# A change to a kernel

A Trainium2 kernel in Tile. Each change is traced through the code before it is run; then its result is given, and at the end why.

## The inputs

From the reference program:

~~~python
D_MODEL = 2048
BATCH = 1
SEQ = 256
DEPTH = 2
NSA_HEADS = 8
NSA_KV_HEADS = 2
NSA_HEAD_DIM = 64
NSA_GROUP = NSA_HEADS // NSA_KV_HEADS
NSA_WIDTH = NSA_HEADS * NSA_HEAD_DIM
NSA_KV_WIDTH = NSA_KV_HEADS * NSA_HEAD_DIM
CMP_LEN = 32
CMP_STRIDE = 16
CMP_HIDDEN = 256
SLC_BLOCK = 64
SLC_TOPK = 16
WINDOW = 512
Q_BLOCK = 128
ROPE_THETA = 500000.0
ROPE_DIMS = NSA_HEAD_DIM // 4
S5_WIDTH = 512
S5_GROUP_CH = 16
S5_GROUPS = S5_WIDTH // S5_GROUP_CH
S5_STATE = 64
GDN_HEADS = 8
GDN_HEAD_DIM = 128
GDN_WIDTH = GDN_HEADS * GDN_HEAD_DIM
GDN_CONV = 4
GDN_CHUNK = 64
MIX_WIDTH = NSA_WIDTH + S5_WIDTH + GDN_WIDTH
D_FF = 5504
FFN_CONV = 3
EPS = 1e-6
NEG_BIG = -1e30
IN_SPLITS = (NSA_WIDTH,) + (NSA_KV_WIDTH,) * 6 + (3 * NSA_HEADS, S5_WIDTH, 3 * GDN_WIDTH, GDN_WIDTH, GDN_HEADS, GDN_HEADS)
IN_COLS = sum(IN_SPLITS)
kernel_name = 'hymba_nsa_s5_gdn_convffn'
~~~

The reference program's inputs, by name, type and shape:

~~~text
x: float32 [1, 256, 2048]
attn_norm: float32 [2, 2048]
w_in: float32 [2, 2048, 5928]
nsa_q_norm: float32 [2, 64]
nsa_kc_norm: float32 [2, 64]
nsa_ks_norm: float32 [2, 64]
nsa_kw_norm: float32 [2, 64]
cmp_pe: float32 [2, 32, 64]
cmp_k_w1: float32 [2, 32, 64, 256]
cmp_k_w2: float32 [2, 256, 64]
cmp_v_w1: float32 [2, 32, 64, 256]
cmp_v_w2: float32 [2, 256, 64]
nsa_out_norm: float32 [2, 512]
s5_lam_re: float32 [2, 32, 64]
s5_lam_im: float32 [2, 32, 64]
s5_log_dt: float32 [2, 32]
s5_b_re: float32 [2, 32, 64, 16]
s5_b_im: float32 [2, 32, 64, 16]
s5_c_re: float32 [2, 32, 16, 64]
s5_c_im: float32 [2, 32, 16, 64]
s5_d: float32 [2, 512]
s5_w_glu: float32 [2, 512, 512]
s5_out_norm: float32 [2, 512]
gdn_conv: float32 [2, 4, 3072]
gdn_a_log: float32 [2, 8]
gdn_dt_bias: float32 [2, 8]
gdn_norm: float32 [2, 128]
w_out: float32 [2, 2048, 2048]
ffn_norm: float32 [2, 2048]
ffn_w_in: float32 [2, 2048, 11008]
ffn_conv: float32 [2, 3, 11008]
ffn_conv_b: float32 [2, 11008]
ffn_w_out: float32 [2, 5504, 2048]
~~~

## The kernel

This version passes the check below. Parts that the changes do not touch are left out, as marked.

~~~python
import numpy as np
import concourse.bass as bass
import concourse.tile as tile
from concourse import mybir
F32 = mybir.dt.float32
F32R = mybir.dt.float32r
BF16 = mybir.dt.bfloat16
AF = mybir.ActivationFunctionType
OP = mybir.AluOpType
AX = mybir.AxisListType
PSUM = bass.MemoryType.PSUM
DEPTH = 2
D = 2048
T = 256
KT = D // 128
FF = 5504
NF = FF // 128
EPS = 1e-6
# ... lines 19 to 25 stand in the diff
LEVELS = (32, 64, 128)
C_Q, C_KC, C_VC, C_KS, C_VS, C_KW, C_VW = 0, 512, 640, 768, 896, 1024, 1152
C_NG, C_U, C_QKV, C_Z, C_A, C_B = 1280, 1304, 1816, 4888, 5912, 5920
def _cut(kts, n):
    kts = list(kts)
    m = -(-len(kts) // n)
    q, r = divmod(len(kts), m)
    out, at = [], 0
    for i in range(m):
# ... lines 35 to 38 left out
def _gemm_parts(kts):
    return _cut(kts, 8)
def _weights():
    u = []
    for i, (a, b) in enumerate(XS_KT):
        u.append((("xs", i), (b - a) * 296))
    def cols(*keys):
        for c in keys:
            for i, p in enumerate(_gemm_parts(range(KT))):
# ... lines 48 to 63 stand in the diff
        for c in range(16):
            for i, p in enumerate(_gemm_parts(ks)):
                u.append((("wo", o, c, i), len(p) * 128))
    for hf, fs in enumerate(HALVES):
        for f in fs:
            for s in "gu":
                for i, p in enumerate(_gemm_parts(range(KT))):
                    u.append((("f" + s, f, i), len(p) * 128))
        for c in range(16):
            for i, p in enumerate(_gemm_parts(fs)):
                u.append((("fo", hf, c, i), len(p) * 128))
    off, at = {}, 0
# ... lines 76 to 79 left out
def _pack_weights(inp, l, off, total):
    out = np.empty(total, np.float32)
    def put(key, a):
        o, n = off[key]
        out[o:o + 128 * n].reshape(128, n)[...] = a.reshape(128, n)
    w = inp["w_in"][l].reshape(KT, 128, -1).transpose(1, 0, 2)
    xs = np.r_[C_VS:C_VS + 128, C_VW:C_VW + 128, C_NG:C_NG + 24, C_A:C_A + 8, C_B:C_B + 8]
    for i, (a, b) in enumerate(XS_KT):
        put(("xs", i), w[:, a:b, xs])
    heads = np.arange(64)
    def cols(key, idx, src, kts):
        for i, p in enumerate(_gemm_parts(kts)):
            put(key + (i,), src[:, p][:, :, idx])
    r = np.arange(128)
    for nm, c in (("kc", C_KC), ("vc", C_VC), ("ks", C_KS), ("kw", C_KW)):
        cols((nm,), slice(c, c + 128), w, range(KT))
    for g in range(4):
        cols(("q", g), np.r_[C_Q + 64 * g + heads, C_Q + 64 * (4 + g) + heads], w, range(KT))
        cols(("u", g), slice(C_U + 128 * g, C_U + 128 * g + 128), w, range(KT))
# ... lines 99 to 108 stand in the diff
    for c in range(2):
        for i in range(8):
            put(("z", c, i), w[:, 2 * i:2 * i + 2, C_Z + 512 * c:C_Z + 512 * c + 512])
    wo = inp["w_out"][l]
    perm = np.concatenate([np.r_[64 * g + heads, 64 * (4 + g) + heads] for g in range(4)] + [np.arange(512, D)])
    wo = wo[perm].reshape(KT, 128, D).transpose(1, 0, 2)
    for o, ks in enumerate(OUT_KT):
        for c in range(16):
            cols(("wo", o, c), slice(128 * c, 128 * c + 128), wo, ks)
    wi = inp["ffn_w_in"][l].reshape(KT, 128, 2 * FF).transpose(1, 0, 2)
    wf = inp["ffn_w_out"][l].reshape(NF, 128, D).transpose(1, 0, 2)
    for hf, fs in enumerate(HALVES):
        for f in fs:
            cols(("fg", f), slice(128 * f, 128 * f + 128), wi, range(KT))
            cols(("fu", f), slice(FF + 128 * f, FF + 128 * f + 128), wi, range(KT))
        for c in range(16):
            cols(("fo", hf, c), slice(128 * c, 128 * c + 128), wf, fs)
    return out
def _place(items):
    off, at = {}, 0
# ... lines 129 to 131 left out
    return off, np.ascontiguousarray(np.concatenate([a for _, a in items], axis=1), dtype=np.float32)
def _constants():
    f = np.float32
    p = np.arange(128)
    col, row = p[None, :], p[:, None]
    it = []
    it.append(("ident", np.eye(128, dtype=f)))
    it.append(("mgt", (row > col).astype(f)))
    it.append(("mle", (row <= col).astype(f)))
    it.append(("ones", np.ones((128, 128), f)))
    it.append(("blk2", (row // 64 == np.arange(2)[None, :]).astype(f) / f(64)))
    perm = np.zeros((128, 128), f)
    for b in (0, 64):
        for d in range(8):
            perm[b + d + 8, b + d] = -1
            perm[b + d, b + d + 8] = 1
    it.append(("perm", perm))
    half = 8
    inv = (f(500000.0) ** (-np.arange(half, dtype=f) / f(half))).astype(f)
    def rope(pos):
        ang = pos.astype(f)[None, :] * inv[:, None]
        c, s = np.ones((128, len(pos)), f), np.zeros((128, len(pos)), f)
        for b in (0, 64):
            for o in (0, 8):
                c[b + o:b + o + 8] = np.cos(ang)
                s[b + o:b + o + 8] = np.sin(ang)
        return c, s
    c, s = rope(np.arange(T))
    it += [("rc", c), ("rs", s)]
    c, s = rope(16 * np.arange(16) + 16)
    it += [("kcc", c), ("kcs", s)]
    n = np.arange(16)
# ... lines 164 to 173 stand in the diff
    it.append(("eyeb", np.broadcast_to(np.eye(BASE, dtype=f).reshape(1, -1), (128, BASE * BASE))))
    it.append(("mneg", np.where(col > row, NEG, 0).astype(f)))
    it.append(("mhalf", np.full((128, 16), -0.5, f)))
    it.append(("phalf", np.full((128, 4), 0.5, f)))
    it.append(("euler", np.full((128, 16), np.e, f)))
    return _place(it)
def _params(inp, l):
    def colsof(a, n):
        return a.reshape(n, 128).T
    def rowsof(a):
        return np.broadcast_to(a.reshape(1, -1), (128, a.size))
    def twice(a):
        return np.concatenate([a, a]).reshape(128, 1)
    it = [("an", colsof(inp["attn_norm"][l], 16))]
    for nm in ("q", "kc", "ks", "kw"):
        it.append(("g" + nm, twice(inp[f"nsa_{nm}_norm"][l])))
    it.append(("gno", inp["nsa_out_norm"][l].reshape(2, 4, 64).transpose(0, 2, 1).reshape(128, 4)))
    it.append(("gso", colsof(inp["s5_out_norm"][l], 4)))
    it.append(("sd", colsof(inp["s5_d"][l], 4)))
    it.append(("gcv", inp["gdn_conv"][l].reshape(4, 24, 128).transpose(2, 1, 0).reshape(128, 96)))
    it.append(("alog", rowsof(inp["gdn_a_log"][l])))
    it.append(("dtb", rowsof(inp["gdn_dt_bias"][l])))
    it.append(("gdnn", rowsof(inp["gdn_norm"][l])))
    ft = [("fn", colsof(inp["ffn_norm"][l], 16))]
    ft.append(("fcv", inp["ffn_conv"][l].reshape(3, 86, 128).transpose(2, 1, 0).reshape(128, 258)))
    ft.append(("fcb", colsof(inp["ffn_conv_b"][l], 86)))
    def state(a):
        return a.reshape(16, 2, 64).transpose(1, 2, 0).reshape(128, 16)
    it.append(("lre", state(inp["s5_lam_re"][l])))
    it.append(("lim", state(inp["s5_lam_im"][l])))
    it.append(("ldt", state(np.broadcast_to(inp["s5_log_dt"][l][:, None], (32, 64)))))
    it.append(("pe", inp["cmp_pe"][l].reshape(2, 16, 64).transpose(0, 2, 1).reshape(128, 16)))
    for nm in "kv":
        it.append((f"w2{nm}", inp[f"cmp_{nm}_w2"][l].reshape(2, 128, 64).transpose(1, 0, 2).reshape(128, 128)))
    off, out = {}, {}
    for nm, items in (("parm", it), ("parf", ft)):
        o, out[nm] = _place(items)
        off.update({k: (nm,) + v for k, v in o.items()})
    return off, out
def _s5_mats(inp, l):
    out = np.zeros((4, 2, 64, 16, 2, 16), np.float32)
    for i, nm in enumerate(("b_re", "b_im", "c_re", "c_im")):
        a = inp["s5_" + nm][l]
        a = a.transpose(1, 0, 2) if i < 2 else a.transpose(2, 0, 1)
        a = a.reshape(64, 16, 2, 16)
        for gp in range(2):
            out[i, gp, :, :, gp] = a[:, :, gp]
    return np.ascontiguousarray(out.reshape(4, 128, 512).transpose(1, 0, 2))
class _K:
# ... lines 223 to 226 left out
    def c(self, name):
        a, b = self.coff[name]
        return self.cst[:, a:b]
    def p(self, name, j=None, n=1):
        which, a, b = self.poff[name]
        par = getattr(self, which)
        return par[:, a:b] if j is None else par[:, a + j:a + j + n]
# ... lines 234 to 236 left out
    def mm(self, out, lhsT, rhs, start=True, stop=True):
        self.nc.tensor.matmul(out, lhsT, rhs, start=start, stop=stop)
    def mps(self, tag="m"):
        return self.psm.tile([128, 512], F32, name="mps" + tag, tag=tag, bufs=1 if tag == "m" else 2)
# ... lines 241 to 244 left out
        ps = self.mps("h")
# ... lines 246 to 250 left out
        nc.gpsimd.tensor_tensor(r, t, self.c("mhalf")[:, 0:2], OP.pow)
        return t, r
    def spread(self, r):
        ps = self.mps("h")
# ... lines 255 to 260 left out
    def load(self, key):
        o, n = self.woff[key]
        w = self.ap[f"w{self.l}"]
        raw = self.wp.tile([128, 1024], F32, name="raw", tag="raw", bufs=3)
        self.nc.sync.dma_start(raw[:, :n], bass.AP(tensor=w.tensor, offset=o, ap=[[n, 128], [1, n]]))
        return raw, n
    def weight(self, key):
        raw, n = self.load(key)
# ... lines 269 to 272 left out
    def product(self, key, kts, xh, xl):
        ps = self.psg.tile([128, 512], F32, name="gps", tag="g")[:, 0:256]
        parts = _gemm_parts(kts)
        n, i = len(list(kts)), 0
        for j, part in enumerate(parts):
            hi, lo = self.weight(key + (j,))
            for m, k in enumerate(part):
                h, o = hi[:, 128 * m:128 * m + 128], lo[:, 128 * m:128 * m + 128]
                self.mm(ps, h, xh[k], start=(i == 0), stop=False)
                self.mm(ps, h, xl[k], start=False, stop=False)
                self.mm(ps, o, xh[k], start=False, stop=(i == n - 1))
                i += 1
        return ps
    def product_tok(self, units, xh, xl, n, after=lambda i: None):
        ps = [self.psg.tile([128, 512], F32, name="gps", tag="g")[:, 0:n] for _ in range(2)]
        for i, (key, a, b) in enumerate(units):
            hi, lo = self.weight(key)
            for k in range(a, b):
                h, o = hi[:, (k - a) * n:(k - a + 1) * n], lo[:, (k - a) * n:(k - a + 1) * n]
                for t in range(2):
                    s = slice(128 * t, 128 * t + 128)
                    self.mm(ps[t], xh[k][:, s], h, start=(k == 0), stop=False)
                    self.mm(ps[t], xh[k][:, s], o, start=False, stop=False)
                    self.mm(ps[t], xl[k][:, s], h, start=False, stop=(k == KT - 1))
            after(i)
        return ps
    def xparts(self, gain):
        nc = self.nc
        xh, xl = [], []
# ... lines 302 to 308 left out
    def slot(self, name, dt=F32):
        return self.kp.tile([128, T], dt, name=name, tag="slot")
# ... lines 311 to 317 left out
        s = self.xp.tile([128, T], F32, name="sq", tag="sq", bufs=1)
# ... lines 319 to 333 left out
    def norm(self, acc):
        t, r = self.tokstat(acc, 1.0 / D, EPS)
        ps = self.spread(r)
        R = self.xp.tile([128, T], F32, name="R", tag="R", bufs=1)
        self.nc.scalar.activation(out=R, in_=ps[:, 0:256], func=AF.Copy)
        return t, r, R
    def conv(self, ps, R, tap, n, bias, pool, name):
# ... lines 341 to 345 left out
        if bias is None:
            nc.scalar.activation(out=a, in_=p, func=AF.Identity, scale=tap(n - 1))
        else:
            nc.scalar.activation(out=a, in_=p, func=AF.Identity, scale=tap(n - 1), bias=bias)
# ... lines 350 to 352 left out
    def ffn(self, last):
        nc, tc = self.nc, self.tc
        xh, xl = self.xparts("fn")
        _, _, R = self.norm(self.acc)
        with tc.tile_pool(name="ffn", bufs=2, reuse_waits="tile") as fp, \
                tc.tile_pool(name="ffg", bufs=23, reuse_waits="tile") as gp:
            for hf, fs in enumerate(HALVES):
                gh, gl = {}, {}
                for f in fs:
                    out = []
                    for s, j in (("g", f), ("u", NF + f)):
                        ps = self.product(("f" + s, f), range(KT), xh, xl)
                        out.append(self.conv(ps, R, lambda i: self.p("fcv", 3 * j + i), 3,
                                             self.p("fcb", j), fp, "cva" + s))
                    sg = fp.tile([128, T], F32, name="sg", tag="sg")
                    nc.scalar.activation(out=sg, in_=out[0], func=AF.Silu)
                    g = fp.tile([128, T], F32, name="gg", tag="gg")
# ... lines 370 to 375 left out
                for c in range(16):
                    ps = self.product(("fo", hf, c), fs, gh, gl)
# ... lines 378 to 380 left out
    def out_proj(self, o, xh, xl):
        nc = self.nc
        if o:
            self.acc = self.squares()
        for c in range(16):
            ps = self.product(("wo", o, c), OUT_KT[o], xh, xl)
            nc.vector.tensor_tensor(self.x[c], ps, self.x[c], OP.add)
            if o:
                self.add_square(self.acc, c)
    def later(self, *fs):
        self.queue.extend(fs)
    def step(self, n=1):
        for _ in range(min(n, len(self.queue))):
            self.queue.pop(0)()
    def pool(self, name, bufs, side="left", **k):
        p = self.tc.tile_pool(name=name, bufs=bufs, side=side, reuse_waits="tile", **k)
        return p, p.__enter__()
    def close(self, p):
        p.__exit__(None, None, None)
    def mixers(self, xh, xl, kept):
        nc, tc = self.nc, self.tc
        mx = self.mx
        self.queue = []
        self.er, self.r, self.R = self.norm(self.acc)
        self.og = mx.tile([128, 2, 1024], F32, name="og")
        self.so = mx.tile([128, 4, T], F32, name="so")
        self.vns = mx.tile([128, 2, 256], F32, name="vns")
        self.gates = mx.tile([128, 2, 24], F32, name="gates")
        self.gg = mx.tile([128, 2, 8], F32, name="gg_")
        self.beta = mx.tile([128, 2, 8], F32, name="beta")
# ... lines 411 to 461 stand in the diff
                if k < 4:
                    self.split_to(mh[k], ml[k], self.no[:, k, :])
                elif k < 8:
                    self.split_to(mh[k], ml[k], self.so[:, k - 4, :])
                else:
                    pt = self.psg.tile([128, 512], F32, name="gps", tag="g")[:, 0:256]
                    for a in range(2):
# ... lines 469 to 477 stand in the diff
        self.close(gdn)
    def small_columns(self, ps):
        nc = self.nc
        lg = self.small([2, 40], "lg")
        for a in range(2):
            r = self.r[:, a:a + 1]
            nc.scalar.activation(out=self.vns[:, a, :], in_=ps[a][:, 0:256], func=AF.Identity, scale=r)
            nc.vector.tensor_scalar(lg[:, a, :], ps[a][:, 256:296], r, None, OP.mult)
        th = self.small([2, 24], "th")
        nc.scalar.activation(out=th, in_=lg[:, :, 0:24], func=AF.Tanh, scale=0.5)
        nc.vector.tensor_scalar(self.gates, th, 0.5, 0.5, OP.mult, OP.add)
        tb = self.small([2, 8], "tb")
        nc.scalar.activation(out=tb, in_=lg[:, :, 32:40], func=AF.Tanh, scale=0.5)
        nc.vector.tensor_scalar(self.beta, tb, 0.5, 0.5, OP.mult, OP.add)
        xa = self.small([2, 8], "xa")
        dtb = self.p("dtb").rearrange("p (o h) -> p o h", o=1).to_broadcast([128, 2, 8])
# ... lines 494 to 498 left out
        nc.gpsimd.tensor_tensor(e, eu, na, OP.pow)
# ... lines 500 to 512 left out
        nc.gpsimd.tensor_tensor(ea, self.c("euler")[:, 0:8], self.p("alog"), OP.pow)
        eab = ea.rearrange("p (o h) -> p o h", o=1).to_broadcast([128, 2, 8])
        nc.vector.scalar_tensor_tensor(self.gg, s, -1.0, eab, OP.mult, OP.mult)
    def windows(self, nm, raw):
        nc = self.nc
        t2 = self.ns.tile([128, 2, T], F32, name="t2" + nm)
        for kv in range(2):
            src = raw[64 * kv:64 * kv + 64, :]
            nc.gpsimd.dma_start(t2[0:64, kv, 0:240], src[:, 0:240])
            nc.gpsimd.dma_start(t2[64:128, kv, 0:240], src[:, 16:256])
            nc.vector.tensor_copy(t2[:, kv, 240:256], self.p("pe"))
        setattr(self, "t2" + nm, t2)
# ... lines 525 to 578 stand in the diff
        a = pool.tile(shape, F32, name=name + "a")
        nc.scalar.activation(out=x, in_=src, func=AF.Copy)
        nc.scalar.activation(out=a, in_=src, func=AF.Square)
        nc.vector.tensor_scalar(a, a, 0.044715, 1.0, OP.mult, OP.add)
        nc.vector.tensor_tensor(a, a, x, OP.mult)
        nc.scalar.activation(out=a, in_=a, func=AF.Tanh, scale=float(np.sqrt(2.0 / np.pi)))
        flat = out if len(out.shape) == 2 else out.rearrange("p a b -> p (a b)")
        nc.vector.scalar_tensor_tensor(flat, a, 1.0, x, OP.add, OP.mult)
    def rope(self, x, n, pool):
        nc = self.nc
        for j in range(0, n, 2):
            rp = self.mps("h")
            self.mm(rp, self.c("perm"), x[:, j:j + 2, :].rearrange("p a t -> p (a t)"))
            t = pool.tile([128, 2, T], F32, name="rt", tag="rt", bufs=2)
            bc = lambda a: a.rearrange("p (o t) -> p o t", o=1).to_broadcast([128, 2, T])
            nc.vector.tensor_tensor(t, rp.rearrange("p (a t) -> p a t", a=2), bc(self.c("rs")), OP.mult)
            nc.gpsimd.tensor_tensor(x[:, j:j + 2, :], x[:, j:j + 2, :], bc(self.c("rc")), OP.mult)
            nc.vector.tensor_tensor(x[:, j:j + 2, :], x[:, j:j + 2, :], t, OP.add)
    def nsa_keys(self, ks, kw):
        nc = self.nc
        self.kk = kk = self.ns.tile([128, 2, T], F32, name="kk")
        st = self.mps("h")
        for j, k in enumerate((ks, kw)):
            sq = self.slot("ksq")
            nc.scalar.activation(out=sq, in_=k, func=AF.Square)
            for a in range(2):
                self.mm(st[:, 4 * j + 2 * a:4 * j + 2 * a + 2], sq[:, 128 * a:128 * a + 128], self.c("blk2"))
        f = self.ns.tile([128, 2, 2, 2], F32, name="kf")
        ff = f.rearrange("p j a k -> p (j a k)")
        nc.vector.tensor_scalar(ff, st[:, 0:8], EPS, None, OP.add)
        nc.gpsimd.tensor_tensor(ff, ff, self.c("mhalf")[:, 0:8], OP.pow)
        fp = self.mps("h")
        for j in range(2):
            for a in range(2):
                o = 256 * j + 128 * a
                for kv in range(2):
                    self.mm(fp[64 * kv:64 * kv + 64, o:o + 128], f[:, j, a, kv:kv + 1].to_broadcast([128, 64]),
                            self.c("ident"))
        for j, (k, g) in enumerate(((ks, "gks"), (kw, "gkw"))):
            nc.vector.scalar_tensor_tensor(kk[:, j, :], k, self.p(g), fp[:, 256 * j:256 * j + 256], OP.mult, OP.mult)
        self.rope(kk, 2, self.ns)
    def nsa_queries_begin(self):
        self.qg = self.ns.tile([128, 4, T], F32, name="qg")
        self.qr = self.qg
        self.qst = self.small([2, 4, 2], "qst")
    def nsa_query(self, g, ps):
        nc = self.nc
        sq = self.slot("qsq")
        nc.scalar.activation(out=sq, in_=ps, func=AF.Square)
        nc.scalar.activation(out=self.qg[:, g, :], in_=ps, func=AF.Identity, scale=self.p("gq"))
        st = self.mps("h")
        for a in range(2):
            self.mm(st[:, 2 * a:2 * a + 2], sq[:, 128 * a:128 * a + 128], self.c("blk2"))
        nc.vector.tensor_copy(self.qst[:, :, g, :], st[:, 0:4].rearrange("p (a k) -> p a k", a=2))
    def nsa_attend(self):
        nc, ns = self.nc, self.ns
        self.rope(self.qg, 4, ns)
        sc = self.small([2, 4, 2], "qsc")
        q16 = lambda t: t.rearrange("p a g k -> p (a g k)")
        eq = self.small([2], "eq")
        nc.vector.tensor_scalar(eq, self.er, EPS, None, OP.mult)
        for a in range(2):
            v = lambda t: t[:, a].rearrange("p g k -> p (g k)")
            nc.vector.tensor_scalar(v(sc), v(self.qst), eq[:, a:a + 1], None, OP.add)
        nc.gpsimd.tensor_tensor(q16(sc), q16(sc), self.c("mhalf"), OP.pow)
        nc.vector.tensor_scalar(q16(sc), q16(sc), 0.125, None, OP.mult)
        cs = [self.mps("h")[:, 0:128].rearrange("p (a g n) -> p a g n", a=2, g=4) for _ in range(2)]
        for kv in range(2):
            r = slice(64 * kv, 64 * kv + 64)
            for a in range(2):
                for g in range(4):
                    self.mm(cs[kv][:, a, g, 0:15], self.qr[r, g, 128 * a:128 * a + 128], self.kcm[r, 0:15])
        pc = ns.tile([128, 2, 8, 15], F32, name="pc")
        for a in range(2):
            big = [128, 8, 15]
            up = lambda t: t.rearrange("p (h o) -> p h o", o=1).to_broadcast(big)
            msk = lambda nm: self.c(nm)[:, 16 * a:16 * a + 15].rearrange("p (o n) -> p o n", o=1).to_broadcast(big)
            w = pc[:, a]
            for kv in range(2):
                nc.vector.tensor_tensor(w[:, 4 * kv:4 * kv + 4], cs[kv][:, a, :, 0:15],
                                        sc[:, a, :, kv:kv + 1].to_broadcast([128, 4, 15]), OP.mult)
            nc.vector.tensor_tensor(w, w, msk("cadd"), OP.add)
            m = self.small([8], "cm")
            nc.vector.tensor_reduce(m, w, AX.X, OP.max)
            nc.vector.tensor_tensor(w, w, up(m), OP.subtract)
            nc.scalar.activation(out=w, in_=w, func=AF.Exp)
            nc.vector.tensor_tensor(w, w, msk("cmul"), OP.mult)
            nc.vector.tensor_reduce(m, w, AX.X, OP.add)
            nc.vector.tensor_scalar(m, m, 1e-30, None, OP.max)
            nc.vector.reciprocal(m, m)
# ... lines 669 to 676 stand in the diff
            for kv in range(2):
                ct = self.mps("s")
                for g in range(4):
                    nc.tensor.transpose(ct[0:15, 128 * g:128 * g + 128], pc[:, a, 4 * kv + g, :], self.c("ident"))
                t = ns.tile([128, 512], F32, name="pt", tag="pt", bufs=3)
                nc.scalar.activation(out=t[0:15, :], in_=ct[0:15, :], func=AF.Copy)
                cts.append(t)
            for r, t in zip(halves, cts):
                self.mm(O[r, :], self.vcm[0:15, r], t[0:15, :], start=True, stop=False)
            P = []
            for kv, r in enumerate(halves):
                for g in range(4):
                    sp = self.mps("h")
                    s = sp[:, 0:2 * nk].rearrange("p (b k) -> p b k", b=2)
                    self.mm(s, self.qr[r, g, 128 * a:128 * a + 128], self.kk[r, :, 0:nk], start=True, stop=False)
                    self.mm(s[:, :, 128 * a:128 * a + 128], self.identb,
                            self.mnegb.rearrange("p (o k) -> p o k", o=1).to_broadcast([128, 2, 128]),
                            start=False, stop=True)
                    scal = sc[:, a, g, kv:kv + 1]
# ... lines 696 to 698 left out
                    p = ns.tile([128, 2, T], F32, name="pp", tag="pp", bufs=8)
                    ls = self.small([2], "ls")
                    for b in range(2):
                        nc.scalar.activation(out=p[:, b, 0:nk], in_=s[:, b, :], func=AF.Exp, scale=scal,
                                             bias=mx[:, b:b + 1], accum_out=ls[:, b:b + 1])
                    nc.vector.reciprocal(ls, ls)
                    h = 4 * kv + g
# ... lines 706 to 709 left out
            for b in range(2):
                for kt in range(a + 1):
                    pts = []
                    for kv in range(2):
                        tp = self.mps("s")
                        for g in range(4):
                            nc.tensor.transpose(tp[:, 128 * g:128 * g + 128],
                                                P[4 * kv + g][:, b, 128 * kt:128 * kt + 128], self.c("ident"))
                        t = ns.tile([128, 512], F32, name="pt", tag="pt", bufs=3)
                        if kv:
                            nc.vector.tensor_copy(t, tp)
                        else:
                            nc.scalar.activation(out=t, in_=tp, func=AF.Copy)
                        pts.append(t)
                    for kv, r in enumerate(halves):
                        self.mm(O[r, :], self.vns[:, kt, 128 * b + 64 * kv:128 * b + 64 * kv + 64], pts[kv],
                                start=False, stop=(b == 1 and kt == a))
            sq = ns.tile([128, 512], F32, name="osq", tag="rt", bufs=2)
            nc.scalar.activation(out=sq, in_=O, func=AF.Square)
            nc.vector.tensor_tensor(sq[:, 0:256], sq[:, 0:256], sq[:, 256:512], OP.add)
            nc.vector.tensor_tensor(sq[:, 0:128], sq[:, 0:128], sq[:, 128:256], OP.add)
            st = self.mps("s")
            self.mm(st[:, 0:1], sq[:, 0:128], self.c("ones")[:, 0:1])
            f = self.small([1], "of")
            nc.vector.tensor_scalar(f, st[:, 0:1], 1.0 / 512, EPS, OP.mult, OP.add)
            nc.gpsimd.tensor_tensor(f, f, self.c("mhalf")[:, 0:1], OP.pow)
            fp = self.mps("s")
            self.mm(fp[:, 0:128], f.to_broadcast([128, 128]), self.c("ident"))
            fs = ns.tile([128, 128], F32, name="ofs", tag="ofs", bufs=2)
            nc.scalar.activation(out=fs, in_=fp[:, 0:128], func=AF.Copy)
# ... lines 740 to 742 left out
    def s5t(self, dt=F32):
        return self.s5.tile([128, 512], dt, name="s5tmp", tag="s5tmp", bufs=4)
    def s5_tables(self):
        nc = self.nc
        s5 = self.s5
# ... lines 748 to 755 left out
        st = lambda n: self.sm.tile([128, 16], F32, name="s5" + n, tag="s5" + n, bufs=1)
# ... lines 757 to 814 left out
        pc, pq = cs, sn
        n = 1
        t2 = st("t2")
        while n < SCAN:
            m = 512 // n if n > 32 else 16
            for a in range(0, 16, m):
                b = a + m
                t_ = self.s5t()[:, 0:m * n].rearrange("p (q t) -> p q t", q=m)
                C, S = tb[:, 0, a:b, 0:n], tb[:, 1, a:b, 0:n]
# ... lines 824 to 838 left out
            pc, pq = nc_, ns_
# ... lines 840 to 842 left out
    def s5_tile(self, ct):
        xs = {}
        for q in range(4):
            self.later(lambda q=q: xs.__setitem__(q, self.s5_pair(ct, q)))
        self.later(lambda: self.s5_out(ct, xs))
    def s5_pair(self, ct, q):
        nc, s5 = self.nc, self.s5
# ... lines 850 to 866 left out
        for c in range(NS):
# ... lines 868 to 870 left out
            if c < NS - 1:
# ... lines 872 to 874 left out
                pc, pq = self.pend[0][:, pr:pr + 1], self.pend[1][:, pr:pr + 1]
# ... lines 876 to 887 left out
    def s5_out(self, ct, xs):
        nc, s5 = self.nc, self.s5
# ... lines 890 to 902 left out
    def s5_finish(self):
        nc, s5 = self.nc, self.s5
        gh, gl, w = [], [], []
        st = {}
        def parts():
            for ct in range(4):
                ho = s5.tile([128, 512], F32R, name="tX", tag="tX", bufs=5)
                h, o = ho[:, 0:256], ho[:, 256:512]
                self.split_to(h, o, self.so[:, ct, :])
                gh.append(h)
                gl.append(o)
        def gate(ct):
            if ct == 0:
                w.extend(self.weight(("glu", i)) for i in range(2))
                st["acc"] = s5.tile([128, T], F32, name="s5acc")
            acc = st["acc"]
            ps = self.mps()[:, 0:256]
            for k in range(4):
                o = 512 * (k % 2) + 128 * ct
                hi, lo = w[k // 2][0][:, o:o + 128], w[k // 2][1][:, o:o + 128]
                self.mm(ps, hi, gh[k], start=(k == 0), stop=False)
                self.mm(ps, hi, gl[k], start=False, stop=False)
                self.mm(ps, lo, gh[k], start=False, stop=(k == 3))
            t = s5.tile([128, T], F32, name="s5t", tag="s5y")
            nc.scalar.activation(out=t, in_=ps, func=AF.Tanh, scale=0.25)
            y = self.so[:, ct, :]
            nc.vector.scalar_tensor_tensor(y, t, 1.0, y, OP.add, OP.mult)
            if ct == 0:
                nc.scalar.activation(out=acc, in_=y, func=AF.Square)
            else:
                q = s5.tile([128, T], F32, name="s5q", tag="s5a")
                nc.scalar.activation(out=q, in_=y, func=AF.Square)
                nc.gpsimd.tensor_tensor(acc, acc, q, OP.add)
        def norm():
            _, r = self.tokstat(st["acc"], 1.0 / 512, 16 * EPS)
            fp = self.spread(r)
            for ct in range(4):
                y = self.so[:, ct, :]
                nc.vector.scalar_tensor_tensor(y, y, self.p("gso", ct), fp[:, 0:256], OP.mult, OP.mult)
        self.later(parts, lambda: [gate(ct) for ct in range(4)], norm)
# ... lines 943 to 955 left out
    def gdn_head(self, h):
# ... lines 957 to 962 left out
        g1, g2 = self.gg[:, 0, h:h + 1], self.gg[:, 1, h:h + 1]
# ... lines 964 to 981 left out
        S = self.small([2], "gS")
        for a, p_ in enumerate((pa, pb)):
            j = gd.tile([128, 128], F32, name="junk", tag="junk", bufs=1)
            nc.vector.scalar_tensor_tensor(j, p_[:, 0:128], 1.0, self.c("ident"), OP.mult, OP.mult,
                                           accum_out=S[:, a:a + 1])
# ... lines 987 to 999 left out
        vp = self.mps("h")
        for a in range(2):
            nc.tensor.transpose(vp[:, 128 * a:128 * a + 128], self.vt[:, 128 * a:128 * a + 128], self.c("ident"))
        for a in range(2):
            nc.scalar.activation(out=self.vb[:, e, a, :], in_=vp[:, 128 * a:128 * a + 128], func=AF.Identity,
                                 scale=sk[:, a:a + 1])
        qs = self.slot("qs")
        nc.scalar.activation(out=qs, in_=kq[1], func=AF.Square)
        sp = self.mps("h")
# ... lines 1009 to 1013 left out
    def gdn_solve(self, h0):
        nc, gd = self.nc, self.gd
        nq, vb, fe = self.nq, self.vb, self.fe
        ident = self.c("ident")
        diag = bass.AP(tensor=nq.tensor, offset=nq.offset, ap=[nq.ap[0], [768, 2], [512, 2], [1, 128]])
        tl = lambda n: gd.tile([128, 512], F32, name=n, tag=n)
        at = lambda t, j: t[:, 128 * j:128 * j + 128]
# ... lines 1021 to 1083 left out
        nc.gpsimd.tensor_tensor(f, f, self.c("mhalf")[:, 0:4], OP.pow)
# ... lines 1085 to 1089 left out
    def gdn_gate(self, c, ps):
        nc, gd = self.nc, self.gd
        gn = self.p("gdnn").rearrange("p (o d) -> p o d", o=1).to_broadcast([128, 4, 128])
        for a in range(2):
            zr = self.zr[:, a:a + 1]
            t = gd.tile([128, 512], F32, name="zt", tag="gw", bufs=1)
            nc.scalar.activation(out=t, in_=ps[a], func=AF.Tanh, scale=zr)
            nc.vector.scalar_tensor_tensor(t, t, 1.0, ps[a], OP.add, OP.mult)
            nc.vector.scalar_tensor_tensor(self.og[:, a, 512 * c:512 * c + 512].rearrange("p (h d) -> p h d", h=4),
                                           t.rearrange("p (h d) -> p h d", h=4), zr, gn, OP.mult, OP.mult)
    def run(self):
        nc, tc = self.nc, self.tc
        pool = lambda name, bufs, **k: tc.tile_pool(name=name, bufs=bufs, **k)
        with pool("const", 1) as cp, pool("par", 1) as self.pp, pool("w", 3) as self.wp, \
# ... lines 1104 to 1108 left out
            kept = self.ap["x"]
# ... lines 1110 to 1115 left out
            nc.vector.tensor_copy(self.identb, self.c("ident"))
            nc.vector.tensor_copy(self.mnegb, self.c("mneg"))
            parts = self.xparts("an")
# ... lines 1119 to 1124 left out
            for l in range(self.depth):
# ... lines 1126 to 1136 left out
                else:
                    kept = dr.tile([128, KT, T], F32, name=f"kept{l}")
                    for k in range(KT):
                        nc.sync.dma_start(kept[:, k, :], self.x[k])
                    parts = self.xparts("an")
    def residual(self, src):
        self.x = [self.slot("x") for k in range(KT)]
        for k in range(KT):
            self.nc.sync.dma_start(self.x[k], src[:, k, :])
    def params(self, name):
        a = self.ap[f"{name}{self.l}"]
        t = self.pp.tile([128, a.shape[1]], F32, name=name, tag=name)
        self.nc.scalar.dma_start(t, a)
        return t
def _arrays(inputs, depth=DEPTH):
    inp = {k: np.asarray(v) for k, v in inputs.items()}
# ... lines 1153 to 1174 left out
~~~

## The check

Each version is built for the chip and then run in the instruction-level simulator with its race detector on. The run must end, and the outputs must be finite and agree with the reference within bounds. A version can fail by a data race, a semaphore race, a deadlock, NaN or inf, wrong values, a read of memory that it has not written, or a refusal by the build. The simulator fills memory that was never written with NaN and refuses most reads of bytes that still belong to an earlier tile. Tile gives a tile its slot at its first write; tiles of one tag take their slots in the order in which the code first writes them, while other ready work may be reordered; a deadlock over slots is found when the kernel is built.

## Change 1, to the kernel above

~~~diff
--- before.py
+++ after.py
@@ -19,7 +19,9 @@
 NEG = -1e30
 HALVES = (range(0, 22), range(22, 43))
 XS_KT = ((0, 3), (3, 6), (6, 9), (9, 12), (12, 14), (14, 16))
-OUT_KT = (list(range(14)), [14, 15])
+OUT_KT = (list(range(4, 14)), [14, 15, 0, 1, 2, 3])
+ORDER = ("xs u0 u1 u2 u3 S( h0 z0 h1 g0 h2 h3 g2 z1 h4 h5 g4 S) N( kc vc ks kw key h6 cmp h7 g6 q0 q1 q2 q3 att a0 a1 "
+         "res p0 o0 p1 o1 N)").split()
 SCAN = 128
 NS = T // SCAN
 BASE = 16
@@ -48,16 +50,19 @@
                 u.append((c + (i,), len(p) * 128))
     def head(h):
         cols(("gq", h), ("gk", h), ("gv", h))
-    cols(("kc",), ("vc",), ("ks",), ("kw",), *[("q", g) for g in range(4)])
-    for s in "kv":
-        for i in range(4):
-            u.append((("w1" + s, i), 4 * 256))
-    cols(*[("u", i) for i in range(4)])
-    for c in range(2):
-        for i in range(8):
-            u.append((("z", c, i), 2 * 512))
-    for h in range(8):
-        cols(("gq", h), ("gk", h), ("gv", h))
+    for t in ORDER:
+        if t[0] == "h" and t[1:].isdigit():
+            head(int(t[1:]))
+        elif t[0] in "qu" and t[1:].isdigit():
+            cols((t[0], int(t[1:])))
+        elif t in ("kc", "vc", "ks", "kw"):
+            cols((t,))
+        elif t[0] == "z":
+            for i in range(8):
+                u.append((("z", int(t[1:]), i), 2 * 512))
+        elif t == "cmp":
+            for i in range(8):
+                u.append((("w1", i), 4 * 256))
     for i in range(2):
         u.append((("glu", i), 2 * 512))
     for o, ks in enumerate(OUT_KT):
@@ -99,10 +104,9 @@
     for h in range(8):
         for j, nm in enumerate(("gq", "gk", "gv")):
             cols((nm, h), C_QKV + 1024 * j + 128 * h + r, w, range(KT))
-    for s in "kv":
-        a = inp[f"cmp_{s}_w1"][l].reshape(2, 16, 64, 256).transpose(0, 2, 1, 3).reshape(128, 16, 256)
-        for i in range(4):
-            put(("w1" + s, i), a[:, 4 * i:4 * i + 4])
+    for i in range(8):
+        put(("w1", i), np.concatenate([inp[f"cmp_{s}_w1"][l].reshape(2, 16, 64, 256)[:, i + o].reshape(128, 256)
+                                       for s in "kv" for o in (0, 8)], axis=1))
     a = inp["s5_w_glu"][l].reshape(4, 128, 512).transpose(1, 0, 2)
     for i in range(2):
         put(("glu", i), a[:, 2 * i:2 * i + 2])
@@ -164,10 +168,9 @@
     ok = np.stack([(16 * n[None, :] + 31 <= row + 128 * b) & (n[None, :] < 15) for b in range(2)], 1)
     it.append(("cmul", ok.astype(f).reshape(128, 32)))
     it.append(("cadd", np.where(ok, 0, NEG).astype(f).reshape(128, 32)))
-    sel = np.zeros((128, 32), f)
-    sel[:32] = np.eye(32)
+    sel = np.eye(32, dtype=f)
     sel[31] = 1
-    it.append(("sel", sel))
+    it.append(("sel", np.tile(sel, (4, 1))))
     for s_ in LEVELS:
         m = (row // s_ == col // s_) & (row % s_ < s_ // 2) & (col % s_ >= s_ // 2)
         it.append((f"lv{s_}T", m.T.astype(f)))
@@ -411,51 +414,31 @@
         self.zr = mx.tile([128, 2], F32, name="zr")
         self.no = mx.tile([128, 4, T], F32, name="no")
         gdn, self.gd = self.pool("gdn", 2)
-        nsa, self.ns = self.pool("nsa", 1, "right")
         nc.vector.tensor_scalar(self.zr, self.r, 0.5, None, OP.mult)
-        ps = self.product_tok([(("xs", i), a, b) for i, (a, b) in enumerate(XS_KT)], xh, xl, 296)
-        self.small_columns(ps)
-        raw = {}
-        for nm in ("kc", "vc", "ks", "kw"):
+        raw, open_ = {}, {}
+        mh, ml = {}, {}
+        ticks = [0.0, 0.0]
+        def tick():
+            ticks[0] += ticks[1]
+            while ticks[0] >= 1:
+                ticks[0] -= 1
+                self.step()
+        def key(nm):
             ps = self.product((nm,), range(KT), xh, xl)
             raw[nm] = self.slot("nraw")
             nc.vector.tensor_tensor(raw[nm], ps, self.R, OP.mult)
             if nm in ("kc", "vc"):
                 self.windows(nm, raw[nm])
-        self.nsa_keys(raw["ks"], raw["kw"])
-        self.nsa_queries_begin()
-        for g in range(4):
-            ps = self.product(("q", g), range(KT), xh, xl)
-            self.nsa_query(g, ps)
-        self.compress()
-        self.nsa_attend()
-        self.uT = [self.slot("uT") for i in range(4)]
-        for i in range(4):
-            ps = self.product(("u", i), range(KT), xh, xl)
-            nc.vector.tensor_tensor(self.uT[i], ps, self.R, OP.mult)
-        for c in range(2):
-            ps = self.product_tok([(("z", c, i), 2 * i, 2 * i + 2) for i in range(8)], xh, xl, 512)
-            self.gdn_gate(c, ps)
-        self.close(nsa)
-        s5, self.s5 = self.pool("s5", 1, "right")
-        self.s5_tables()
-        for i in range(4):
-            self.s5_tile(i)
-        self.s5_finish()
-        per = -(-len(self.queue) // 22)
-        for h in range(8):
+        def head(h):
             for j, nm in enumerate(("gq", "gk", "gv")):
                 ps = self.product((nm, h), range(KT), xh, xl)
                 self.gdn_conv(h, j, ps)
-                self.step(per)
+                tick()
             self.gdn_head(h)
-            if h % 2:
-                self.gdn_solve(h - 1)
-        self.step(len(self.queue))
-        self.close(s5)
-        self.residual(kept)
-        self.parf = self.params("parf")
-        mh, ml = {}, {}
+        def gate(c):
+            ps = self.product_tok([(("z", c, i), 2 * i, 2 * i + 2) for i in range(8)], xh, xl, 512,
+                                  lambda i: tick() if i % 2 else None)
+            self.gdn_gate(c, ps)
         def parts(ks):
             for k in ks:
                 mh[k], ml[k] = self.slot("mh", F32R), self.slot("ml", F32R)
@@ -469,9 +452,65 @@
                         nc.tensor.transpose(pt[:, 128 * a:128 * a + 128],
                                             self.og[:, a, 128 * (k - 8):128 * (k - 8) + 128], self.c("ident"))
                     self.split_to(mh[k], ml[k], pt)
-        for o, ks in enumerate(OUT_KT):
-            parts(ks)
-            self.out_proj(o, mh, ml)
+        n = 0
+        for t in ORDER[ORDER.index("S("):ORDER.index("S)")]:
+            n += 4 if t[0] == "z" else 3 if t[0] == "h" else 1 if t[0] in "qk" or t == "vc" else 0
+        for t in ORDER:
+            a, d = t[0], t[1:]
+            if t == "xs":
+                ps = self.product_tok([(("xs", i), a, b) for i, (a, b) in enumerate(XS_KT)], xh, xl, 296)
+                self.small_columns(ps)
+            elif a == "u":
+                if d == "0":
+                    self.uT = [self.slot("uT") for i in range(4)]
+                ps = self.product(("u", int(d)), range(KT), xh, xl)
+                nc.vector.tensor_tensor(self.uT[int(d)], ps, self.R, OP.mult)
+            elif t == "S(":
+                s5, self.s5 = self.pool("s5", 1, "right")
+                self.s5_tables()
+                for i in range(4):
+                    self.s5_tile(i)
+                self.s5_finish()
+                ticks[1] = len(self.queue) / n + 1e-9
+            elif t == "S)":
+                self.step(len(self.queue))
+                self.close(s5)
+            elif t == "N(":
+                nsa, self.ns = self.pool("nsa", 1, "right")
+            elif t == "N)":
+                self.close(nsa)
+            elif t in ("kc", "vc", "ks", "kw"):
+                key(t)
+                tick()
+            elif t == "key":
+                self.nsa_keys(raw["ks"], raw["kw"])
+            elif a == "h":
+                head(int(d))
+            elif a == "g":
+                self.gdn_solve(int(d))
+            elif a == "z":
+                gate(int(d))
+            elif a == "q":
+                if d == "0":
+                    self.nsa_queries_begin()
+                ps = self.product(("q", int(d)), range(KT), xh, xl)
+                self.nsa_query(int(d), ps)
+                tick()
+            elif t == "cmp":
+                self.compress()
+            elif t == "att":
+                self.nsa_attend()
+            elif t == "a0":
+                self.nsa_half(0)
+            elif t == "a1":
+                self.nsa_half(1)
+            elif t == "res":
+                self.residual(kept)
+                self.parf = self.params("parf")
+            elif a == "p":
+                parts(OUT_KT[int(d)])
+            elif a == "o":
+                self.out_proj(int(d), mh, ml)
         self.tap("no", self.no)
         self.tap("so", self.so)
         self.tap("og", self.og)
@@ -525,54 +564,53 @@
     def compress(self):
         nc, tc = self.nc, self.tc
         hp = self.mps("s")
-        for j, s in enumerate("kv"):
-            t2 = getattr(self, "t2" + s + "c").rearrange("p k (n i) -> p (k n) i", i=16)
-            for q in range(4):
-                w, _ = self.load(("w1" + s, q))
-                for i in range(4):
-                    ii = 4 * q + i
-                    self.mm(hp[0:32, 256 * j:256 * j + 256], t2[:, :, ii], w[:, 256 * i:256 * i + 256],
-                            start=(ii == 0), stop=(ii == 15))
-        if True:
-            hs = self.ns.tile([128, 512], F32, name="hs", tag="rt", bufs=2)[0:32]
-            nc.scalar.activation(out=hs, in_=hp[0:32, :], func=AF.Copy)
-            ht = self.mps("s")
+        t2 = [getattr(self, f"t2{s}c").rearrange("p k (n i) -> p (k n) i", i=16) for s in "kv"]
+        for q in range(8):
+            w, _ = self.load(("w1", q))
             for j in range(4):
-                self.mm(ht[:, 32 * j:32 * j + 32], hs[:, 128 * j:128 * j + 128], self.c("sel")[0:32, :])
-            g = self.ns.tile([128, 4, 32], F32, name="cg")
-            self.gelu2(g, ht[:, 0:128], self.ns, "cg", [128, 128])
-            kp = self.mps("s")
-            for kv in range(2):
-                for f in range(2):
-                    self.mm(kp[64 * kv:64 * kv + 64, 0:15], self.p("w2k", 64 * f, 64), g[:, f, 16 * kv:16 * kv + 15],
-                            start=(f == 0), stop=(f == 1))
-            vp = self.mps("s")
-            for kv in range(2):
-                for f in range(2):
-                    self.mm(vp[0:15, 64 * kv:64 * kv + 64], g[:, 2 + f, 16 * kv:16 * kv + 15], self.p("w2v", 64 * f, 64),
-                            start=(f == 0), stop=(f == 1))
-            self.vcm = self.ns.tile([128, 128], F32, name="vcm")
-            nc.vector.tensor_scalar(self.vcm[0:15, :], vp[0:15, 0:128], 0.5, None, OP.mult)
-            kc = self.ns.tile([128, 16], F32, name="kcm")
-            sq = self.ns.tile([128, 16], F32, name="kcsq")
-            nc.scalar.activation(out=kc[:, 0:15], in_=kp[:, 0:15], func=AF.Copy, scale=0.5)
-            nc.scalar.activation(out=sq[:, 0:15], in_=kp[:, 0:15], func=AF.Square, scale=0.5)
-            sp = self.mps("s")
-            self.mm(sp[0:15, 0:2], sq[:, 0:15], self.c("blk2"))
-            f = self.ns.tile([128, 2], F32, name="kcf")
-            nc.vector.tensor_scalar(f[0:15], sp[0:15, 0:2], EPS, None, OP.add)
-            nc.gpsimd.tensor_tensor(f[0:15], f[0:15], self.c("mhalf")[0:15, 0:2], OP.pow)
-            fp = self.mps("s")
-            for kv in range(2):
-                self.mm(fp[64 * kv:64 * kv + 64, 0:15], f[0:15, kv:kv + 1].to_broadcast([15, 64]),
-                        self.c("ident")[0:15, 0:15])
-            nc.vector.scalar_tensor_tensor(kc[:, 0:15], kc[:, 0:15], self.p("gkc"), fp[:, 0:15], OP.mult, OP.mult)
-            self.kcm = self.ns.tile([128, 16], F32, name="kcr")
-            rp = self.mps("s")
-            self.mm(rp[:, 0:15], self.c("perm"), kc[:, 0:15])
-            nc.vector.tensor_tensor(sq[:, 0:15], rp[:, 0:15], self.c("kcs")[:, 0:15], OP.mult)
-            nc.vector.tensor_tensor(kc[:, 0:15], kc[:, 0:15], self.c("kcc")[:, 0:15], OP.mult)
-            nc.vector.tensor_tensor(self.kcm[:, 0:15], kc[:, 0:15], sq[:, 0:15], OP.add)
+                self.mm(hp[32 * j:32 * j + 32, 0:256], t2[j // 2][:, :, q + 8 * (j % 2)], w[:, 256 * j:256 * j + 256],
+                        start=(q == 0), stop=(q == 7))
+        hs = self.ns.tile([128, 512], F32, name="hs", tag="rt", bufs=2)[:, 0:256]
+        nc.scalar.activation(out=hs, in_=hp[:, 0:256], func=AF.Copy)
+        ht = self.mps("s")
+        for j in range(4):
+            r = slice(64 * (j // 2), 64 * (j // 2) + 64)
+            o = 128 * (j % 2)
+            self.mm(ht[:, 32 * j:32 * j + 32], hs[r, o:o + 128], self.c("sel")[r, :])
+        g = self.ns.tile([128, 4, 32], F32, name="cg")
+        self.gelu2(g, ht[:, 0:128], self.ns, "cg", [128, 128])
+        kp = self.mps("s")
+        for kv in range(2):
+            for f in range(2):
+                self.mm(kp[64 * kv:64 * kv + 64, 0:15], self.p("w2k", 64 * f, 64), g[:, f, 16 * kv:16 * kv + 15],
+                        start=(f == 0), stop=(f == 1))
+        vp = self.mps("s")
+        for kv in range(2):
+            for f in range(2):
+                self.mm(vp[0:15, 64 * kv:64 * kv + 64], g[:, 2 + f, 16 * kv:16 * kv + 15], self.p("w2v", 64 * f, 64),
+                        start=(f == 0), stop=(f == 1))
+        self.vcm = self.ns.tile([128, 128], F32, name="vcm")
+        nc.vector.tensor_scalar(self.vcm[0:15, :], vp[0:15, 0:128], 0.5, None, OP.mult)
+        kc = self.ns.tile([128, 16], F32, name="kcm")
+        sq = self.ns.tile([128, 16], F32, name="kcsq")
+        nc.scalar.activation(out=kc[:, 0:15], in_=kp[:, 0:15], func=AF.Copy, scale=0.5)
+        nc.scalar.activation(out=sq[:, 0:15], in_=kp[:, 0:15], func=AF.Square, scale=0.5)
+        sp = self.mps("s")
+        self.mm(sp[0:15, 0:2], sq[:, 0:15], self.c("blk2"))
+        f = self.ns.tile([128, 2], F32, name="kcf")
+        nc.vector.tensor_scalar(f[0:15], sp[0:15, 0:2], EPS, None, OP.add)
+        nc.gpsimd.tensor_tensor(f[0:15], f[0:15], self.c("mhalf")[0:15, 0:2], OP.pow)
+        fp = self.mps("s")
+        for kv in range(2):
+            self.mm(fp[64 * kv:64 * kv + 64, 0:15], f[0:15, kv:kv + 1].to_broadcast([15, 64]),
+                    self.c("ident")[0:15, 0:15])
+        nc.vector.scalar_tensor_tensor(kc[:, 0:15], kc[:, 0:15], self.p("gkc"), fp[:, 0:15], OP.mult, OP.mult)
+        self.kcm = self.ns.tile([128, 16], F32, name="kcr")
+        rp = self.mps("s")
+        self.mm(rp[:, 0:15], self.c("perm"), kc[:, 0:15])
+        nc.vector.tensor_tensor(sq[:, 0:15], rp[:, 0:15], self.c("kcs")[:, 0:15], OP.mult)
+        nc.vector.tensor_tensor(kc[:, 0:15], kc[:, 0:15], self.c("kcc")[:, 0:15], OP.mult)
+        nc.vector.tensor_tensor(self.kcm[:, 0:15], kc[:, 0:15], sq[:, 0:15], OP.add)
     def gelu2(self, out, src, pool, name, shape):
         nc = self.nc
         x = pool.tile(shape, F32, name=name + "x")
@@ -669,8 +707,11 @@
             gt = self.gates[:, a, :].rearrange("p (h b) -> p h b", b=3)[:, :, 0]
             nc.vector.tensor_tensor(m, m, gt, OP.mult)
             nc.vector.tensor_tensor(w, w, up(m), OP.mult)
+        self.qsc, self.pc = sc, pc
+    def nsa_half(self, a):
+        nc, ns, sc, pc = self.nc, self.ns, self.qsc, self.pc
         halves = [slice(0, 64), slice(64, 128)]
-        for a in range(2):
+        if True:
             nk = 128 * (a + 1)
             O = self.mps()
             cts = []
~~~

### Trace

1. Hunks, in order.
- `OUT_KT` becomes k 4..13, then 14, 15, 0..3; `ORDER` is added.
- `_weights`: offsets follow `ORDER`; `("w1", i)` has 8 units of 1024 columns.
- `_pack_weights`: each `w1` unit holds k and v at taps i and i+8.
- `sel` becomes `eye(32)` with row 31 all ones, tiled 4 times: [128, 32].
- `mixers`: s5 now precedes nsa on the right side; z gates interleave with gdn heads; `gdn` and `nsa` stay open through `res` and the projections. Tags `slot`, `g`, `m`, `h`, `s`, `raw`.
- `compress`: `hp` as four 32-partition groups, `hs` [128, 256], new `ht` matmuls on 64-row operands.
- `nsa_half` is split off; `sc` and `pc` pass through `self`.

2. Weight keys. The `ORDER` loop in `_weights`: "h0".."h7" go to `head`; "u0", "q0" to `cols`; "key" has t[0] "k" but is not in the tuple and adds nothing; "g0", "att", "a0", "res", "p0", "o0" add nothing. Every key that `put` and `load` name gets an offset. `load` looks up by key, so order does not matter for values.

3. `w1` layout. `reshape(2,16,64,256)[:, i+o]` is (2,64,256), giving [128, 256] with partition 64*half + d. Concatenated columns: j=0 k tap i, j=1 k tap i+8, j=2 v tap i, j=3 v tap i+8. The matmul uses `t2[j // 2][:, :, q + 8 * (j % 2)]` with `w[:, 256*j:...]`. For q=0: taps 0, 8, 0, 8; q=7: 7, 15, 7, 15. The pairing matches, and n = 1024 fills `raw`.

4. `hp` accumulation. Is one group's `start` clearing another's bits? Outputs are `hp[32*j:32*j+32, 0:256]`, quadrants 0..3 of one bank, M=32, K=128. The Trainium skill, "PSUM — Partial Sum Buffer", states that a first matmul clears only the quadrants it writes and that groups in different quadrants are independent. At q=0 each j starts its own quadrant; q=1..7 add. Column tiles may share a bank, and 0/32/64/96 are valid tile positions. `hs` reads all 128 partitions, columns 0:256, all written.

5. `ht` arithmetic. For j=0: `hs[0:64, 0:128]` against `sel[0:64]`. Rows 0..31 hold k partial A, rows 32..63 partial B; the tiled `sel` gives A[c] + A[31] + B[c] + B[31], the full sum plus the positional row 31. j=1 is k hidden 128:256; j=2, 3 take rows 64:128, the v partials. `g[:, f]` for k and `g[:, 2+f]` for v keep their old meaning. Values agree.

6. `ht` placement. `ht = self.mps("s")` is one [128, 512] fp32 tile, one bank. The four matmuls write columns 0:32, 32:64, 64:96, 96:128 on all 128 partitions (M=128), so all four quadrants of that bank. Operands start at partition 0 for j=0, 1 and at partition 64 for j=2, 3, with K=64. By the Trainium skill, "TensorE: Matmul & The Clock Gate", the operands' start partition sets the row tile, and matmuls in distinct row groups run concurrently. So j=1 (rows 0..63) and j=2 (rows 64..127) are different row tiles writing the same bank and quadrants. Before the change all four used rows 0:32, one row tile.

7. What orders j=1 against j=2? They are consecutive in the loop, with no instruction between. Both read `hs`, written by one activation, and the constant `sel`; j=2 becomes ready with j=0. Their outputs are disjoint columns, so no data dependency links them. Two TensorE instructions on one tile get queue order only, which does not keep different row tiles apart in a bank. The PSUM page cited in step 4 states that different row tiles may not access one bank at once, that software must separate them, and that such writes raise the collision error at four or more fp32 columns; here each writes 32. The printed attention code gives each row half its own tile, `cs = [self.mps("h") ... for _ in range(2)]` and one `sp` per (kv, g); the new loop has no such split. This is a bank conflict between two unordered TensorE writes, present on every schedule.

8. `nsa_half` reads `sc`, a `self.small` tile, and `pc` in `ns`. "att", "a0", "a1" are adjacent, so the allocation sequence between them is the old one. The pool stays open until "N)". `self.gates` and `self.vns` come from "xs", the first token.

9. S5 queue. `s5_tile` queues 5 steps each, 20; `s5_finish` queues 3; 23 plus whatever `s5_tables` queues. n over "S(".."g4": six heads × 3 = 18, two gates × 4 = 8, g tokens 0, total 26. The ratio is 23/26 + 1e-9; `gate` ticks at i = 1, 3, 5, 7. "S)" drains the rest before `close(s5)`; later ticks in `key` and q meet an empty queue and `step` pops nothing. `uT[0..3]` are written by u0..u3 before "S(".

10. Tick inside `product_tok`: two `gps` tiles of tag `g` stay open while a queued step runs. The printed s5 steps use `mps()`; the PSUM use of `s5_pair` and `s5_out` is left out. If a tick runs the `gate(ct)` step, it calls `weight`, sharing tag `raw`; with 23 steps that step is the 22nd, at about tick 25, inside h5, between products. The body and `bufs` of `weight` are left out.

11. `og` order. `gdn_gate(c)` writes columns 512c.. of `og`. z0 comes before g0 and g2 (heads 0..3); z1 before g4 and g6. `gdn_solve` is thus always preceded by its gate, as before. g0 follows h0, z0, h1; `gdn_gate` uses tag `gw` with bufs 1 in `gd`; whether `gdn_head` holds that tag is in omitted lines.

12. Projections. p0 needs `so` (k 4..7, done at "S)") and `og` for k 8..13, written by g0..g4. p1 needs k 14, 15 (g6) and `no` (a0, a1). Packing uses the same `OUT_KT` lists: parts of 10 cut 5+5, of 6 one part, 768 columns, within 1024. Squares accumulate in o=1, still last.

13. Space and slots. p0 now holds 20 `slot` tiles plus 16 x, against 28 plus 16 before. `nsa` and `gdn` are both open as they were earlier; `gdn` with s5 also. During h6 the `nraw` tiles of ks and kw are already consumed by "key". The `slot` pool size is left out, so a slot deadlock or overflow cannot be summed; nothing printed raises the peak.

14. Weighing. Packing, `sel` and the reorder give correct values by steps 2, 3, 5, 11 and 12. A build-time slot deadlock or space refusal would come first but rests on unseen lines and is only possible. The row-tile conflict in the `ht` loop, j=1 against j=2, follows from printed lines and occurs at "cmp" in layer 0. The forecast is a PSUM bank race there.

Verdict before the run: it fails with a data race (chance of passing: 22 in 100).

### Result

The version failed with a data race.

~~~text
PsumBankConflict: PSUM bank conflict (core 0): PE WRITE(mpss_4365) and the earlier PE WRITE(mpss_4365) both use PSUM bank 6, partitions 0-31, and nothing orders them: the earlier instruction is PE instruction #2079 and engine PE is only synchronized with PE instructions through #2077. PSUM collision: two Tensor Engine matmuls from different row tiles (stationary operands at SBUF partitions 0 and 64, tiling mode 64x128) write the same PSUM bank quadrant (partitions 0-127 and 0-127) without ordering. The PE array runs different row tiles of one tiling mode concurrently; on trn2 this is NRT error 1004 (PSUM_COLLISION) at 4 or more fp32 columns per matmul and silently wrong sums at 1-2 columns.
Prior Instruction I-4367 :  PE Matmult out=[dt.float32@mpss_4365_set+32:[[512, 128], [1, 32]]] in=[dt.float32@cst_122_set+1250:[[2086, 64], [1, 32]], dt.float32@hs_4363_set+128:[[512, 64], [1, 128]]] start_tensor_calc=True stop_tensor_calc=True tile_size=(64, 128) tile_position=(0, 0) 
Current Instruction I-4368 :  PE Matmult out=[dt.float32@mpss_4365_set+64:[[512, 128], [1, 32]]] in=[dt.float32@cst_122_set+134754:[[2086, 64], [1, 32]], dt.float32@hs_4363_set+32768:[[512, 64], [1, 128]]] start_tensor_calc=True stop_tensor_calc=True tile_size=(64, 128) tile_position=(64, 0) 
~~~

## Trying a fix

Step 7 found this fault. I-4367 is j=1 (stationary `hs` at partition 0, output column 32) and I-4368 is j=2 (partition 64, column 64), both writing `ht`, `mpss_4365`, in bank 6. The repair gives each 64-row half its own PSUM tile.

~~~diff
--- before.py
+++ after.py
@@ -573,11 +573,13 @@
         hs = self.ns.tile([128, 512], F32, name="hs", tag="rt", bufs=2)[:, 0:256]
         nc.scalar.activation(out=hs, in_=hp[:, 0:256], func=AF.Copy)
-        ht = self.mps("s")
+        ht = [self.mps("s") for _ in range(2)]
         for j in range(4):
             r = slice(64 * (j // 2), 64 * (j // 2) + 64)
             o = 128 * (j % 2)
-            self.mm(ht[:, 32 * j:32 * j + 32], hs[r, o:o + 128], self.c("sel")[r, :])
+            c = 32 * (j % 2)
+            self.mm(ht[j // 2][:, c:c + 32], hs[r, o:o + 128], self.c("sel")[r, :])
         g = self.ns.tile([128, 4, 32], F32, name="cg")
-        self.gelu2(g, ht[:, 0:128], self.ns, "cg", [128, 128])
+        for j in range(2):
+            self.gelu2(g[:, 2 * j:2 * j + 2, :], ht[j][:, 0:64], self.ns, f"cg{j}", [128, 64])
         kp = self.mps("s")
         for kv in range(2):
~~~

Rows 0..63 now write one bank and rows 64..127 another, so the row tiles never meet in a bank. Tag `s` has two buffers: the second `ht` tile takes the slot of `hp`, already read into `hs`, and `kp` waits for a GELU read. The two [128, 64] calls need at most the old scratch total. A later fault in the reordered schedule, hidden by this stop, is the main risk; a pass is likely. Chance of passing: 82 in 100.

The patched version passed the check.

The pass confirms that separate `ht` tiles remove the conflict and that the reordered schedule ends with right values; the patched version was not run on a chip. The patch cures the fault without ordering the two row tiles against each other, and keeps the packing and the 64-row operands. It takes a second `s` bank during the loop and replaces the one GELU call over [128, 128] with two over [128, 64]. The forecast's "takes the slot of `hp`" is not certain: both `ht` tiles are written after `hs` has read `hp`, so either may take it.

## Why change 1 failed

The deciding rule is in the message and in the Trainium skill, "PSUM — Partial Sum Buffer", which agree: different row tiles of one tiling mode must not write one bank quadrant at once, and disjoint columns do not help. The earlier loop was protected because every operand started at partition 0, rows `0:32`. Each new matmul writes 32 columns, above the limit of four for the error, so a chip would be harmed too (not run).

The trace in hindsight. Steps 6 and 7 decided it, and both hold. Steps 9, 10, 11 and 13 rested on left-out lines: what `s5_tables` queues, the PSUM use of `s5_pair` and `s5_out`, the bodies of `weight`, `gdn_head` and `gdn_solve`, the `slot` pool size. The simulator ran the failing version, so its build met no slot deadlock or space refusal, which settles the doubt of steps 13 and 14. The patched version passed the whole check, so those lines hid no second fault that the check can find; the trace named none.

To carry over. When a change slices matmul operands to start at different partitions, such as `hs[0:64]` and `hs[64:128]`, check whether the outputs share a PSUM bank quadrant; disjoint columns and PE queue order do not separate row tiles of one tiling mode. Such matmuls, when they are of one tiling mode, need outputs in different bank quadrants, which separate PSUM tiles give, or a wait or an explicit drain that orders them, or operands that all use one row tile.
